# A change to a kernel

A Trainium2 kernel in raw Bass. Each change is traced through the code before it is run; then its result is given, and at the end why.

## The inputs

From the reference program:

~~~python
D_MODEL = 1024
BATCH = 1
SEQ = 512
DEPTH = 1
CHUNK = 64
Q_BLOCK = 128
EPS = 1e-6
DN_HEADS = 8
DN_DK = 128
DN_DV = 128
DN_CONV = 4
MLA_HEADS = 8
MLA_NOPE = 128
MLA_ROPE = 64
MLA_DV = 128
MLA_KV_RANK = 256
ROPE_THETA = 10000.0
D_FF = 2816
FFN_CONV = 3
DN_QK = DN_HEADS * DN_DK
DN_V = DN_HEADS * DN_DV
MLA_QD = MLA_HEADS * (MLA_NOPE + MLA_ROPE)
MLA_VD = MLA_HEADS * MLA_DV
IN_SPLITS = (DN_QK, DN_QK, DN_V, DN_V, DN_HEADS, DN_HEADS, MLA_QD, MLA_KV_RANK, MLA_ROPE, D_MODEL, D_MODEL)
D_IN = DN_QK * 2 + DN_V * 2 + DN_HEADS * 2 + MLA_QD + MLA_KV_RANK + MLA_ROPE + 2 * D_MODEL
HEAD_DIM = 64
RWKV_HEADS = 8
RWKV_WIDTH = RWKV_HEADS * HEAD_DIM
ATT_HEADS = 8
ATT_WIDTH = ATT_HEADS * HEAD_DIM
IDX_HEADS = 8
IDX_DIM = 64
DECAY_RANK = 64
AAA_RANK = 64
GATE_RANK = 128
MAX_TOPK = 256
D_FF_2 = ((8 * D_MODEL // 3 + 255) // 256) * 256
NORM_EPS = 1e-6
LNX_EPS = 64e-5
RWKV_COLS = 3 * RWKV_WIDTH + DECAY_RANK + AAA_RANK + GATE_RANK
ATT_COLS = 3 * ATT_WIDTH
def setup_inputs(seed=0):
    out = dict(first_inputs(seed))
    for name, value in second_inputs(seed + 1).items():
        if name != "x":
            out[name + "_2"] = value
    return out
def setup_inputs(seed=0):
    import zlib
    import numpy as np
    out = dict(_drawn_inputs(seed))
    spreads = {}
    factors = {'norm1_w': 7.674,
     'dn_norm_w': 8.0,
     'mla_kv_norm_w': 8.0,
     'mla_w_uk': 2.77,
     'mla_q_norm_w': 8.0,
     'mla_k_norm_w': 8.0,
     'norm2_w': 18.355,
     'ffn_conv_b': 25.565,
     'w_decay_up_2': 70.848,
     'k_k_2': 200.0,
     'k_a_2': 12.707,
     'lnx_g_2': 200.0,
     'lnx_b_2': 200.0,
     'norm1_g_2': 5.786,
     'w0_2': 26.568,
     'r_k_2': 6.86,
     'w_o_att_2': 23.841,
     'norm2_g_2': 64.0}
    for name, (base, spread) in spreads.items():
        noise = np.random.default_rng([zlib.crc32(name.encode()), seed]).standard_normal(out[name].shape)
        drawn = base * np.exp(spread * noise) if base else spread * noise
        out[name] = __import__('jax').numpy.asarray(drawn.astype(out[name].dtype))
    for name, factor in factors.items():
        out[name] = (out[name] * factor).astype(out[name].dtype)
    return out
~~~

## The kernel

This version passes the check below. Parts that the changes do not touch are left out, as marked.

~~~python
from contextlib import ExitStack
from itertools import chain
import numpy as np
import concourse.bass as bass
from concourse import mybir
F32 = mybir.dt.float32
F32R = mybir.dt.float32r
I32 = mybir.dt.int32
ALU = mybir.AluOpType
ACT = mybir.ActivationFunctionType
AX_X = mybir.AxisListType.X
P = 128
S = 512
D = 1024
KD = D // P
NT = S // P
H = 8
FF = 2816
NF = FF // P
HALF = H // 2
# ... lines 21 to 63 left out
    def wait_ge(self, *wanted):
        pass
# ... lines 66 to 121 left out
UNITS = [(p, qt) for p in range(H // 2) for qt in range(NT)]
PANELS = [("qkv", 12), ("z", 4), ("mkv", 2), ("mq", 6), ("ukv", 2)]
# ... lines 124 to 132 left out
def build(nc, a):
# ... lines 134 to 139 left out
    with ExitStack() as ctx:
# ... lines 141 to 192 left out
        def ahead(eng, name, i=0):
            if eng in split_before:
                split_before[eng](last[name, i])
        def filled(eng, name, i=0):
            ahead(eng, name, i)
            eng.wait_ge(pe_done, last[name, i])
        def read(name, i=0):
            return bank_read[bank(name, i)], use(name, i) + 1
        def emptied(eng, name, i=0):
            ahead(eng, name, i)
            eng.wait_ge(*read(name, i))
# ... lines 204 to 295 left out
        def tensor_program(pe, te, counting):
# ... lines 297 to 420 left out
            def block_1():
# ... lines 422 to 629 left out
                for h in range(H):
# ... lines 631 to 638 left out
                project("mq", h_mix, 1)
                ada(7)
                project("mq", h_mix, 2, i0=1)
                ada(8)
                project("mq", h_mix, 1, i0=3)
                column_sums("kvn", 0, [tile(12), tile(13)], [(sem("kv_sq"), i + 1) for i in range(2)])
                project("mq", h_mix, 1, i0=4)
                ada(9)
                project("mq", h_mix, 2, i0=5)
                ada(10)
                project("mq", h_mix, 1, i0=7)
                project("mq", h_mix, 2, i0=8)
                ada(11)
                project("mq", h_mix, 2, i0=10)
                begin("qss")
                for h in range(H):
                    pe.wait_ge(sem("nope_sq"), h + 1)
                    mm(pst("qss")[0:H, :], const("head_sums")[:, 7 - h:15 - h], tile(MV + h), start=(h == 0), stop=False)
                for p in range(4):
                    pe.wait_ge(sem("qr_sq"), p + 1)
                    ins = mm(pst("qss")[0:H, :], const("head_sums")[:, 22 - 2 * p:30 - 2 * p], tile(QR_SQUARE[p]), start=False, stop=(p == 3))
# ... lines 660 to 663 left out
                for h in range(H):
                    begin("uk", h)
                    for k in range(2):
                        ins = product(pst("uk", h), [x[:, k, h * P:(h + 1) * P] for x in w], latent(k), k == 0, k == 1)
                    end(ins)
                done_with("ukv", 0)
                narrow_turn("qss", ("qss", 0), tile(MV + 7), H)
# ... lines 671 to 721 left out
            def block_2():
# ... lines 723 to 775 left out
                def later_values(t):
# ... lines 777 to 780 left out
                    for h in range(H):
# ... lines 782 to 824 left out
                def solved_keys(t):
# ... lines 826 to 829 left out
                    for h in range(H):
# ... lines 831 to 833 left out
                def solved_values(t, e):
# ... lines 835 to 837 left out
                    for h in range(H):
                        ins = mm(pst(("u", t, e))[eb, h * 64:(h + 1) * 64], pair(RW_AX + 2 * t, h % 2)[:, h // 2, eb], tile(NVT[t])[:, h * 64:(h + 1) * 64],
                                 start=(h == 0), stop=(t + e == 0 and h == H - 1))
# ... lines 841 to 865 left out
                def out_values(t):
# ... lines 867 to 869 left out
                    for h in range(H):
# ... lines 871 to 878 left out
                def out_update(t):
# ... lines 880 to 882 left out
                    for h in range(H):
# ... lines 884 to 986 left out
        def _(sp):
# ... lines 988 to 1013 left out
            ada_after = {("mkv", 0): 7, ("mq", 0): 8, ("mq", 1): 9, ("mq", 2): 10, ("mq", 3): 11}
            for (stage, i), n in panels.items():
# ... lines 1016 to 1031 left out
                if (stage, i) == ("gate_dn0", 0):
                    for j in range(8, 12):
                        emptied(sp, "mq", j)
# ... lines 1035 to 1078 left out
        def _(act):
# ... lines 1080 to 1092 left out
            def high_input(name, shift=None, part=(0, KD), stage=None):
                for i in range(*part):
                    if stage and i == 2:
                        ahead(act, *stage)
# ... lines 1097 to 1141 left out
            def attention(name, units, scale, smt, ptt, out, before, between):
                n = len(units)
                for u in range(n + 2):
                    before(u)
                    if u < n:
                        p, qt = units[u]
                        w = (qt + 1) * P
                        ahead(act, (name, "scores", 2 * u + 1))
# ... lines 1150 to 1192 left out
            def block_1():
# ... lines 1194 to 1210 left out
                def conv_silu(n):
# ... lines 1212 to 1214 left out
                    if n in SPLIT_AFTER:
                        ahead(act, "qkv", QKV_ORDER[n + 1])
# ... lines 1217 to 1241 left out
                for t in range(NT):
                    ahead(act, ("kk", t, 1))
# ... lines 1244 to 1308 left out
                for h in range(H):
# ... lines 1310 to 1317 left out
                for i in range(12):
                    filled(act, "mq", i)
# ... lines 1320 to 1323 left out
                    if i < H:
                        link(nc.scalar.copy(tile(QN + i), pst("mq", i)), *read("mq", i))
                    else:
                        link(af(tile(QR_SQUARE[i - H]), pst("mq", i), ACT.Square), sem("qr_sq"), i - H + 1)
                        link(nc.scalar.mul(tile(QN + i), pst("mq", i), col("qn_rope")), *read("mq", i))
# ... lines 1329 to 1341 left out
                link(nc.scalar.copy(tile(MV + 7)[0:H, :], pst("qss")[0:H, :]), *read("qss"))
                for h in range(H):
                    filled(act, "uk", h)
                    link(nc.scalar.copy(tile(KN + h), pst("uk", h)), *read("uk", h))
                logarithm_next()
                filled(act, "qss_turn")
                turned = pst("qss_turn")[:, 0:NT * H].rearrange("p (t h) -> p t h", h=H)
                link(af(sm4[:, Q_LOG, :, 0:H], turned, ACT.Ln, bias=col("eps"), scale=1.0 / 192), *read("qss_turn"))
                link(af(sm4[:, Q_SCALE, :, 0:H], sm4[:, Q_LOG, :, 0:H], ACT.Exp, bias=st[:, 58:59], scale=-0.5), sem("q_scale"), 1)
# ... lines 1351 to 1372 left out
                for j, (name, m) in enumerate(WOVEN_GATES):
                    if j == 2:
                        for h in range(H):
# ... lines 1376 to 1381 left out
                for i in range(KD):
                    if i >= 4:
                        ahead(act, "y_mla1", i - 4)
# ... lines 1385 to 1392 left out
            def block_2():
                norm_squares("down", "rms3", 42)
                ahead(act, "down", KD - 1)
# ... lines 1396 to 1430 left out
                for p in range(4):
                    ahead(act, "kkn", p)
# ... lines 1433 to 1435 left out
                ahead(act, ("rm", 0, 0))
# ... lines 1437 to 1439 left out
                for p in range(4):
                    ahead(act, "rkv", p)
# ... lines 1442 to 1560 left out
                for m in range(8):
                    ahead(act, "ya", m)
# ... lines 1563 to 1572 left out
                ahead(act, "wout", 7)
                rstd("rms4", 0, tile(8), tile(RMS4_RSTD), 1.0 / D, *norm_step("rstd", "rms4"))
                for p in range(11):
                    for j in range(2):
                        i, job = 2 * p + j, 4 * p + j
                        ahead(act, "up_2", job)
# ... lines 1579 to 1591 left out
        def _(dve):
# ... lines 1593 to 1702 left out
            def block_1():
# ... lines 1704 to 1849 left out
                for h in range(H):
# ... lines 1851 to 1855 left out
                for h in range(H):
# ... lines 1857 to 1901 left out
                for h in range(H):
                    dve.wait_ge(sem("nope_sq"), H + h + 1)
                    sq = tile(KSQ[h % 4])[0:64, :]
                    link(tt(sq, sq, krope[0:64, :], ALU.add), sem("k_sq"), h + 1)
                for h in range(H):
# ... lines 1907 to 2174 left out
        def _(pool):
# ... lines 2176 to 2189 left out
                        if q < 3:
                            link(ins)
                        else:
                            link(ins, panel_low, n + 1)
            split_before[pool] = split
            def add_squares(name, base, stage=None):
                for i in range(1, KD - 2):
                    if stage:
                        ahead(pool, stage, i)
                    pool.wait_ge(*norm_step("squares", name, i))
                    ins = tt(tile(base), tile(base), tile(base + i), ALU.add)
                    if i < KD - 3:
                        link(ins)
                    else:
                        link(ins, *norm_step("added", name))
            def low_gated(sfx):
                for i in range(NF):
                    ahead(pool, "up" + sfx, 43 if i >= NG else 4 * (i // 2) + 2 + i % 2)
                    pool.wait_ge(sem("gated_high" + sfx), i + 1)
                    if i < NG:
                        link(tt(tileR(G_LOW + i), tile(i % 4), tileR(G_HIGH + i).bitcast(F32), ALU.subtract), sem("gated_low" + sfx), i + 1)
                    else:
                        rest = G_REST + i - NG
                        link(tt(tileR(rest), tile(rest), hH[:, i - NG, :].bitcast(F32), ALU.subtract), sem("gated_low" + sfx), i + 1)
            def block_1():
                link(g.memset(tile(33)[:, 0:P], 1.0), sem("ones_made"), 1)
                add_squares("rms1", 0)
                for n in range(16):
                    ahead(pool, "qkv", QKV_ORDER[n])
                    if n == 11:
                        ahead(pool, ("kk", 1, 1))
                        ahead(pool, ("kk", 3, 1))
                    pool.wait_ge(sem("conv_silu"), n + 1)
                    if n >= 4:
                        pool.wait_ge(pe_done, last["l2", n - 4])
                    x = tile(Q0 + QKV_ORDER[n])
                    link(tt(tile(24 + n % 4), x, x, ALU.mult), sem("l2_sq"), n + 1)
                    if n in SPLIT_AFTER[:-2]:
                        ahead(pool, "qkv", QKV_ORDER[n + 1])
                ahead(pool, "l2", 11)
                for n in range(8, 16):
                    if n == 12:
                        ahead(pool, "qkv", QKV_ORDER[18])
                    pool.wait_ge(sem("l2_rstd"), n + 1)
                    x = tile(Q0 + QKV_ORDER[n])
                    link(tt(x, x, tile(28 + n % 4), ALU.mult), sem("qk_normed"), n + 1)
                pool.wait_ge(consts_in, 16)
                pool.wait_ge(sem("ax_made"), NT)
                def masks(t):
                    n = 2 * t + 1
                    for hf in range(2):
                        if t:
                            emptied(pool, ("xt6", t - 1, hf))
                            if t == 1:
                                pool.wait_ge(*read("unit_blocks", 1))
                            else:
                                pool.wait_ge(sem("squares_kept"), 1)
                            link(tt(by_block(pair(XTR, hf)), repeated(t, hf), same_block(), ALU.mult), sem("gdn_xtr"), n + hf)
                        link(tt(pair(MK, hf), pair(AX + 2 * t, hf), bm(const("lvl5")), ALU.mult), sem("gdn_mk5"), n + hf)
                    for hf in range(2):
                        filled(pool, ("p5", t, hf))
                        link(tt(pair(MK, hf), pair(AX + 2 * t, hf), bm(const("lvl6")), ALU.mult), sem("gdn_mk6"), n + hf)
                masks(0)
                ahead(pool, "qkv", QKV_ORDER[19])
                masks(1)
                for t in range(1, NT):
                    for hf in range(2):
                        filled(pool, ("kq", t, hf))
                        emptied(pool, ("gb", t, hf))
                        q = ar[:, Q0 + hf * HALF:Q0 + (hf + 1) * HALF, t * P:(t + 1) * P]
                        link(tt(q, q, spare(2 * t + hf), ALU.mult), sem("gdn_qe"), 2 * t + hf - 1)
                masks(2)
                masks(3)
                emptied(pool, ("ot", NT - 1, 1))
                emptied(pool, ("ot", NT - 1, 0))
                for h in range(H):
                    if h >= 4:
                        filled(pool, "onorm", h - 4)
                    link(tt(tile(24 + h % 4), tile(V0 + h), tile(V0 + h), ALU.mult), sem("onorm_sq"), h + 1)
                for i in range(2 * H):
# ... lines 2270 to 2276 stand in the diff
                        pool.wait_ge(pe_done, last["qss", 0])
                    if i >= H + 4:
                        pool.wait_ge(pe_done, last["kss", i - H - 4])
                    x = tile(QN + i) if i < H else tile(KN + i - H)
                    link(tt(tile(MV + i) if i < H else tile(KSQ[i % 4]), x, x, ALU.mult), sem("nope_sq"), i + 1)
                add_squares("rms2", 24, "wo")
                low_gated("")
                add_squares("rms3", 42, "down")
            block_1()
            for p in range(4):
                ahead(pool, "aup", p)
                pool.wait_ge(sem("key_factor"), p + 1)
                ahead(pool, "rkv", 4 + p)
                pool.wait_ge(sem("kap_scaled"), p + 1)
                pool.wait_ge(sem("kk_sq"), p + 1)
                link(tt(tile(KT + p), tile(KT + p), tile(FACTOR[p]), ALU.mult))
                pool.wait_ge(sem("decays"), p + 1)
                link(tt(tile(KT + p), tile(KT + p), tile(40 + p), ALU.mult), sem("kt_ready"), p + 1)
            ahead(pool, ("rm", 0, 0))
            emptied(pool, "kkn", 3)
            for p in range(4):
                emptied(pool, "rkv", p)
                link(tt(tile(RHO + p), tile(RHO + p), tile(EGC_T[p]), ALU.mult), sem("rho_ready"), p + 1)
                link(tt(tile(KK_T[p]), tile(RHO + p), tile(KT + p), ALU.mult), sem("bonus_made"), p + 1)
            filled(pool, "gup", 3)
            for i in (RW_T, 46, 47, 12, 13):
                ins = g.memset(tile(i), 0.0)
                if i != 13:
                    link(ins)
            link(ins, sem("mk_zero"), 1)
            for t in range(NT):
                ahead(pool, ("rw_p5", t - 2, 1) if t >= 2 else "gup", 0 if t >= 2 else 3)
                pool.wait_ge(sem("rw_mk"), t + 1)
                for e in range(2):
                    b, c = slice(64 * e, 64 * e + 32), slice(64 * e + 32, 64 * e + 64)
                    ins = g.memset(tiles2(RW_AX + 2 * t)[b, :, c], 0.0)
                    if e:
                        link(ins, sem("rw_cleared"), t + 1)
                    else:
                        link(ins)
            add_squares("rms4", 0, "wout")
            low_gated("_2")
            add_squares("rms5", 42, "down_2")
            split(last["rms5", 0])
_T = 2 * np.pi
TURN = [201.0 / 32.0]
_r = _T - TURN[0]
TURN.append(float(np.float32(np.round(_r * 2 ** 22) / 2 ** 22)))
TURN.append(float(np.float32(_r - TURN[1])))
PI_IN = float(np.nextafter(np.float32(np.pi), np.float32(0)))
def _panels(w, width=256, size=PANEL):
    out = []
    kt = w.shape[0] // P
    per = size // width
    for n in range(0, w.shape[1], width):
        for k in range(0, kt, per):
            part = w[k * P:min(kt, k + per) * P, n:n + width]
            x = np.zeros((P, per, width), w.dtype)
            x[:, :part.shape[0] // P, :part.shape[1]] = part.reshape(-1, P, part.shape[1]).transpose(1, 0, 2)
            out.append(x.reshape(P, size))
    return out
def _col(v):
    return np.asarray(v).reshape(-1, P).T
def _row(v):
    return np.broadcast_to(np.asarray(v).reshape(1, -1), (P, np.asarray(v).size))
def _pairs(w, n):
    k = w.shape[0]
    return w.reshape(k, 2, n // 256, 256).transpose(0, 2, 1, 3).reshape(k, 2 * n)
def lay_out_2(f, c, out, panels):
    w = f["w_in_2"]
    c["norm1_2"], c["norm2_2"], c["normf"] = _col(f["norm1_g_2"]), _col(f["norm2_g_2"]), _col(f["normf_g_2"])
    c["mu"] = _col(f["tshift_mu_2"])
    for n in ("w0", "a0", "k_k", "k_a", "lnx_g", "lnx_b"):
        c[n] = _col(f[n + "_2"])
    c["r_k"] = _col(f["r_k_2"].reshape(-1))
    c["ln1024"] = np.full((P, 1), 10 * np.log(2.0), np.float32)
    out["lora"] = np.ascontiguousarray(np.stack([np.concatenate([f["w_decay_up_2"], f["a_up_2"]], 0), f["g_up_2"]], 1))
    out["wix"] = np.ascontiguousarray(w[:, 3904:3912].reshape(KD, P, 8).transpose(1, 0, 2))
    kidx = w[:, 3840:3904]
    panels += _panels(w[:, 0:1536]) + _panels(w[:, 1536:1792])
# ... lines 2357 to 2360 left out
def lay_out(i):
# ... lines 2362 to 2369 left out
    q, k, v, z, al, be, mq, ckv, kr, gd, gm = (w_in[:, at[j]:at[j + 1]] for j in range(11))
# ... lines 2371 to 2381 left out
    mq = mq.reshape(D, H, 192)
    nope, rope = mq[:, :, :128].reshape(D, 1024), mq[:, :, 128:].reshape(D, 512)
# ... lines 2384 to 2409 left out
~~~

## The check

Each version is built for the chip and then run in the instruction-level simulator with its race detector on. The run must end, and the outputs must be finite and agree with the reference within bounds. A version can fail by a data race, a semaphore race, a deadlock, NaN or inf, wrong values, a read of memory that it has not written, or a refusal by the build. The simulator fills memory that was never written with NaN and refuses most reads of bytes that still belong to an earlier tile. The race detector takes semaphore waits and drains, with what follows from them, as order. Queue order serves between TensorE's matmuls and transposes, except in the row-tile case below; on another engine it does not order a compute instruction's write after an earlier compute instruction's read, whatever the distance. It also counts as data races, when nothing orders them, two engines on one PSUM bank and 32-partition quadrant, reads included; two matmuls from different row tiles of one tiling mode into one bank and quadrant; and two Pool instructions in which different Q7 cores both read or both write the same 16 partitions, the cores being counted from each operand's start partition. A wait on an engine's compute instruction covers its earlier compute instructions. Most reads of SBUF or PSUM bytes last written under another tensor's name are refused, padding included.

## Change 1, to the kernel above

~~~diff
--- before.py
+++ after.py
@@ -2270,7 +2270,12 @@
                     if i == 0:
                         ahead(pool, "z", 7)
                         pool.wait_ge(sem("o_dn"), H)
-                    emptied(pool, *(("mq", i) if i < H else ("uk", i - H)))
+                    if i < H:
+                        emptied(pool, "mq", i)
+                    else:
+                        if i == H + 4:
+                            ahead(pool, "uk", 7)
+                        pool.wait_ge(*read("uk", i - H))
                     if i == H:
                         pool.wait_ge(sem("k_rotated"), 1)
                     if i == H + 2:
~~~

### Trace

1. There is one hunk, in the Pool loop `for i in range(2 * H)`. For `i < 8` the call is still `emptied(pool, "mq", i)`. For `i = 8..15`, `emptied(pool, "uk", i - H)` becomes a bare `pool.wait_ge(*read("uk", i - H))`, and one `ahead(pool, "uk", 7)` stands before the wait at `i == 12`. No tile, bank, shape or semaphore target changes.

2. What does `emptied` contain? Its body is `ahead(eng, name, i)` then `eng.wait_ge(*read(name, i))`. The wait is therefore kept for all eight `uk` indices with the same semaphore and value. Reads of `tile(KN + h)` still follow ACT's `link(nc.scalar.copy(tile(KN + h), pst("uk", h)), *read("uk", h))`, so data order for the squares is closed by that wait.

3. What does `ahead` do on Pool? `split_before[pool] = split` is set, and `ahead` calls `split(last[name, i])`. The printed tail of the splitting work ends in `link(ins, panel_low, n + 1)` after four quarters. So `ahead` is not a wait alone: it issues Pool instructions that make the low part of weight panels, in panel order, up to a point in TensorE's program. Removing or moving a call moves that production.

4. Which panels lie in this stretch? `PANELS` gives `mq` 6 panels for 12 output tiles, two tiles each, then `ukv` 2. Tiles 6 and 7 use mq panel 3; tiles 8 and 9, panel 4; tiles 10 and 11, panel 5. All `uk` products take their weights from one list `w`, sliced by `h * P:(h + 1) * P`, followed by `done_with("ukv", 0)`; so panel ukv 0 serves uk 0 through uk 7.

5. First trips. At `i = 0` the calls are `ahead(pool, "z", 7)` and then `emptied(pool, "mq", 0)`. By `i = 7` the last call is `split(last["mq", 7])`, which must cover mq panel 3. Pool then raises `nope_sq` to 8. Nothing is altered to this point.

6. Trip `i = 8`. The version before called `split(last["uk", 0])`, which covers mq panels 4 and 5 and ukv 0. Now Pool goes straight to waiting for ACT's read of uk 0. Who produces it? ACT waits in `filled(act, "uk", 0)` for `pe_done` at `last["uk", 0]`. TensorE reaches that product only after `project("mq", h_mix, 2, i0=8)`, `project("mq", h_mix, 2, i0=10)`, the `qss` group and the `ukv` weights.

7. Are those panels low-split already? Between `split(last["mq", 7])` and this wait, Pool makes no further `ahead` call. The next one is at `i == 12`, behind the waits for uk 0, 1, 2 and 3. Within Pool's stream these waits block everything later. If TensorE needs `panel_low` for mq panel 4, 5 or ukv 0, the cycle is Pool waits ACT, ACT waits TensorE, TensorE waits Pool.

8. Might `split` run ahead of its target? Its selection lines are left out, so its bound is not seen. To escape, the call for mq 7 would have to make three panels beyond panel 3, including one of the next stage. Some calls name the exact next output, as `ahead(pool, "qkv", QKV_ORDER[n + 1])`, and `low_gated` steps its target with each pair.

9. Could another engine make the low parts for this stage? The printed panel code that increments `panel_low` sits in the Pool program with its own in-order count `n + 1`. The TensorE wait line itself is left out, but a low part counted that way has its consumer in the panel products, and `w` in `uk` is iterated as a list of weight parts.

10. The wait at `i == H + 2` for `last["qss", 0]` needs mq panels 4 and 5 too: ACT makes the `qr_sq` squares from mq 8 to 11, which the group waits for. It also had its split work covered by the call at `i = 8`. It would stick likewise, though Pool does not get that far.

11. Later trips: at `i = 12` the target uk 7 shares panel ukv 0 with uk 0, so on its own that call is harmless for order. The `kss` wait, `pool.wait_ge(pe_done, last["kss", i - H - 4])`, is unchanged.

12. Weighing: no data order was lost, since every wait remains. The finding is the split work placed behind a wait that depends on it, which is met at `i = 8` on every schedule unless the unseen bound of `split` reaches three panels further. The forecast is a deadlock, with Pool held at the wait for uk 0.

Verdict before the run: it deadlocks (chance of passing: 15 in 100).

### Result

The version deadlocked.

~~~text
DeadlockException: Deadlock detected!
simulate(): machine quiescent with 7 timeline(s) still parked — deadlock:
  Core 0: PE waits for PL, PL waits for ACT, ACT waits for PE.
  Core 0: PE is stuck at I-2652 (EventSemaphore, just before kernel.py:317): panel_low (Sem113) is 24 and must be >= 25. PL I-17789 (TensorTensor, kernel.py:2189) would add 1, but comes 12 instructions after I-17769, where PL is stuck; 122 more instructions would add to it.
  Core 0: PL is stuck at I-17769 (EventSemaphore, just before kernel.py:2286): bank4_read (Sem105) is 22 and must be >= 23. ACT I-11473 (TensorCopy, kernel.py:1345) would add 1, but ACT is stuck at it; 79 more instructions would add to it.
  Core 0: ACT is stuck at I-11473 (TensorCopy, kernel.py:1345): pe_done (Sem100) is 214 and must be >= 215. PE I-2658 (Matmult, kernel.py:319) would add 1, but comes 6 instructions after I-2652, where PE is stuck; 593 more instructions would add to it.
  Core 0: DVE is stuck at I-14795 (TensorTensor, kernel.py:1905): nope_sq (Sem150) is 8 and must be >= 9. PL I-17770 (TensorTensor, kernel.py:2286) would add 1, but comes 1 instruction after I-17769, where PL is stuck; 7 more instructions would add to it.
  Core 0: SP is stuck at I-143 (DMACopy, kernel.py:1001): pe_done (Sem100) is 214 and must be >= 222. PE I-2658 (Matmult, kernel.py:319) would add 1, but comes 6 instructions after I-2652, where PE is stuck; 593 more instructions would add to it.
~~~

## Trying a fix

Steps 6 and 7 found the cycle. PE lacks only ukv 0: twelve, four, two and six panels make the printed 24, and it needs 25. PL waits for bank4_read 23, the read of uk 0. The missing split belongs before that wait; the call at `i == H + 4` can stay.

~~~diff
--- before.py
+++ after.py
@@ -2274,4 +2274,6 @@
                         emptied(pool, "mq", i)
                     else:
+                        if i == H:
+                            ahead(pool, "uk", 0)
                         if i == H + 4:
                             ahead(pool, "uk", 7)
~~~

The call for uk 0 makes the low part of ukv 0 before Pool waits for ACT's read. All eight uk products use that panel, so the waits for uk 1 to 3 need no further split. The risk is the later call with target uk 7: the left-out body of `split` may take panels beyond it and wait for a slot freed only after a `kss` group. Four squares are then done, and the likely margin is small, so a pass is expected. Chance of passing: 88 in 100.

The patched version passed the check.

The pass confirms that a split targeted at `uk` 0 before the wait at `i == H` closes the cycle; the patched version was not run on a chip. This cures the fault, and the added call names the same target, in the same place, as the kernel before the change did through `emptied`; any wait inside `split` stands in left-out lines. It gives up a part of the change: two `ahead` calls serve the eight `uk` outputs, not one. The forecast's likely margin guessed at left-out lines of `split`; the pass shows only that the later call does not block. No other printed place needs mending.

## Why change 1 failed

The deciding rule is in the code and the message: a producer queued behind a wait that depends on it never runs. The kernel before the change kept it through `emptied`, whose `ahead` ran before its wait. A chip would be harmed: the Trainium skill's page on debugging hangs names an unsatisfiable set of semaphore waits as a usual cause.

The trace in hindsight. The forecast of a deadlock was right. Steps 6 and 7 decided it: the `uk` 0 wait on Pool, with no `ahead` until `i == 12`.

Step 10 is false in "It would stick likewise". ACT had reached the `uk` 0 copy, which follows its copy of `qss`, so `last["qss", 0]` was already reached and that wait would have been met.

Steps 6 and 7 leave open that mq panels 4 and 5 were missing. `panel_low` at 24 shows that both were made before Pool's trip `i = 8`. The code up to there is that of the kernel before the change, so its call at `i = 8` had only ukv 0 left to make of the three panels that step 6 lists, and step 10 is also wrong that this call covered the split work for `qss`. This settles step 8, which rested on left-out lines of `split`: Pool had made two panels beyond mq panel 3, one short of the three needed. Step 9 also leaned on an unseen wait in the PE program, which the message confirms at I-2652.

To carry over. When a helper that both issues producer work and waits is replaced by its bare wait, check that the work feeding that wait is still issued earlier on the same engine. Count the panels already made against those the awaited result needs.
